# Hybrid block of gated linear recurrence and latent attention with modulated normalisation

A Trainium2 kernel in Tile, and a series of changes to it. Each change is traced through the code, then its result is given.

The kernel normalises and modulates `x` into the split tiles `hTh` and `hTl`, and projects them with three matmuls per product to keep precision. A chunked recurrence (`prep`, `products`, `tmat`, `chain`, `post`) is interleaved by Python generators with the remaining projections, and its results go to `d_y`. Causal attention then runs over four head pairs: `scores` feeds a queue, `drain` calls `turn` and `mix`, and `mix` multiplies the result into a gate tile `yg`. The output stage splits the eight row blocks of both branches, multiplies by `w_out`, adds `x` and normalises. Tiles take slots from tagged pools at their first write, and the scheduler orders every tracked read and write across engines and DMA queues.

## The inputs

The reference program's inputs, by name, type and shape:

~~~text
x: float32 [1, 1024, 1024]
c: float32 [1, 1024]
positions: int32 [1, 1024]
norm_g: float32 [1, 1024]
w_ada: float32 [1, 1024, 3072]
b_ada: float32 [1, 3072]
w_in: float32 [1, 1024, 3360]
w_vmix_down: float32 [0, 1024, 32]
mu_shift: float32 [1, 1664]
mu_vmix: float32 [0, 32]
w0: float32 [1, 512]
w_decay_up: float32 [1, 64, 512]
a0: float32 [1, 512]
w_iclr_up: float32 [1, 64, 512]
v0: float32 [0, 512]
w_vmix_up: float32 [0, 32, 512]
k_k: float32 [1, 512]
k_a: float32 [1, 512]
r_k: float32 [1, 8, 64]
lnx_w: float32 [1, 512]
lnx_b: float32 [1, 512]
q_norm_g: float32 [1, 384]
kv_norm_g: float32 [1, 256]
w_uq: float32 [1, 384, 768]
w_ukv: float32 [1, 256, 1024]
w_out: float32 [1, 1024, 1024]
final_g: float32 [1024]
~~~

## The kernel

This version passes the check below. Parts that the changes do not touch are left out, as marked.

~~~python
import math
from contextlib import ExitStack, contextmanager
import numpy as np
import concourse.bass as bass
import concourse.tile as tile
from concourse import mybir
from concourse._compat import with_exitstack
F32 = mybir.dt.float32
F32R = mybir.dt.float32r
BF16 = mybir.dt.bfloat16
I32 = mybir.dt.int32
AF = mybir.ActivationFunctionType
ALU = mybir.AluOpType
AX = mybir.AxisListType
PSUM = bass.MemoryType.PSUM
DRAM = bass.MemoryType.DRAM
P = 128
S = 1024
D = 1024
NK = D // P
HALF = 512
H = 8
NP = 4
RW = 512
C = 64
NC_ = S // C
O_LORA = 1536
O_GR = 1664
O_CQ = 2176
O_CKV = 2560
O_KR = 2816
O_GM = 2848
EPS = 1e-6
GN_EPS = 64e-5
KAPPA = math.exp(-0.5)
PRIO = 3000
QUICK = (30,100)
BKR = 6
BV = 4
CB = {"GA": 10, "rq": 3, "KB": 2, "ST": 2, "N": 1}
AHEAD = 2
WRAW = 2
PREP = (0, 1, 2, 3, 4, 5, 7)
PROD = (8, 9, 13, 14)
TURN = (2, 3, 4, 5)
TMAT = (11, 13)
STEPS = (16, 16, 24, 24, 24, 24, 24, 24, 24, 24, 9)
RATE = (2.3, 2.3, 2, 2, 2, 2, 2, 2, 1.7, 0.7, 1)
SCALE = 96 ** -0.5
_COLS = [("c", 8), ("norm_g", 8), ("b_shift", 8), ("b_scale", 8), ("mu", 13), ("a0", 4), ("k_k", 4),
         ("k_a", 4), ("r_k", 4), ("lnx_w", 8), ("lnx_b", 8), ("q_g", 3), ("kv_g", 2),
         ("inv", 1), ("sgn", 1), ("hs_a", 1), ("hs_b", 1), ("ones", 1), ("pw", 1)]
_COL = {}
for _n, _k in _COLS:
    _COL[_n] = sum(k for _, k in _COLS[: len(_COL)])
NCOL = sum(k for _, k in _COLS)
_CST = [("ident", 128), ("blk", 128), ("cum", 128), ("m_a", 128), ("m_b", 128), ("caus", 128)]
_CS = {}
for _n, _k in _CST:
    _CS[_n] = (sum(k for _, k in _CST[: len(_CS)]), _k)
NCST = sum(k for _, k in _CST)
@with_exitstack
def hymba_kernel(ctx: ExitStack, tc: tile.TileContext, x, pos, cols, cst, winit, w_ada, b_gate, w_in, w_lora, w0,
                 w_uqn, w_uqr, w_k, w_v, w_out, final_g, out, dbg=None):
    nc = tc.nc
    V, A, G, T, SY = nc.vector, nc.scalar, nc.gpsimd, nc.tensor, nc.sync
    def tap(name, ap):
        if dbg is not None and name in dbg:
            SY.dma_start(dbg[name], ap)
    def pool(stack, name, bufs=1, **kw):
        if kw.get("space") is not DRAM:
            kw["reuse_waits"] = "tile"
        return stack.enter_context(tc.tile_pool(name=name, bufs=bufs, **kw))
    const = pool(ctx, "const")
    dram = pool(ctx, "dram", space=DRAM)
    colt = const.tile([P, NCOL], F32, name="colt")
    SY.dma_start(colt[:], cols)
    cstt = const.tile([P, NCST], F32, name="cstt")
    def col(name, i=0):
        return colt[:, _COL[name] + i: _COL[name] + i + 1]
    def cs(name):
        a, n = _CS[name]
        return cstt[:, a: a + n]
    ident = cs("ident")
    identb = const.tile([P, P], BF16, name="identb")
    causb = const.tile([P, P], BF16, name="causb")
    rs = [const.tile([P, 8], F32, name=f"rs{i}") for i in range(2)]
    d_cos = dram.tile([P, S], F32, name="d_cos")
    d_sin = dram.tile([P, S], F32, name="d_sin")
    d_gate = dram.tile([1, D], F32, name="d_gate")
    d_bv = [dram.tile([P, S], F32, name=f"d_bv{p}") for p in range(NP)]
    d_y = [dram.tile([P, S], F32, name=f"d_y{p}") for p in range(NP)]
    d_gr = [dram.tile([P, S], F32, name=f"d_gr{p}") for p in range(NP)]
    d_gm = [dram.tile([P, S], F32, name=f"d_gm{p}") for p in range(NP)]
    d_c = [dram.tile([P, S], F32, name=f"d_c{p}") for p in range(5)]
    d_kr = dram.tile([2, 32, S], F32, name="d_kr")
    d_n = [dram.tile([32, 32, 32], F32, name=f"d_n{i}") for i in range(8)]
    d_w = [dram.tile([32, 32, 32], F32, name=f"d_w{i}") for i in range(8)]
    d_qr = dram.tile([2, H, 32, S], F32, name="d_qr")
# ... lines 100 to 104 left out
    hTh = [hpool.tile([P, S], F32R, name=f"hTh{k}") for k in range(NK)]
    hTl = [hpool.tile([P, S], F32R, name=f"hTl{k}") for k in range(NK)]
    w_in_r = w_in.rearrange("(k p) n -> p k n", p=P)
    def load_w(c0, m, dst=wpool, nb=4, src=wpool, nr=WRAW):
        parts = []
        for q in range(2):
            ks = slice(q * 4, q * 4 + 4)
            raw = src.tile([P, 4, P], F32, tag="wraw", name="wraw", bufs=nr)
            hi = dst.tile([P, 4, P], F32R, tag="whi", name="whi", bufs=nb - 1)
            lo = dst.tile([P, 4, P], F32R, tag="wlo", name="wlo", bufs=nb - 1)
            SY.dma_start(raw[:, :, :m], w_in_r[:, ks, c0:c0 + m])
            A.copy(hi[:, :, :m], raw[:, :, :m])
            G.tensor_tensor(lo[:, :, :m], raw[:, :, :m], hi[:, :, :m].bitcast(F32), ALU.subtract)
            parts.append((hi, lo))
        return parts
    def mm3(ps, m, w, hsl, k, first, last):
        hi, lo = w[k // 4]
        a, b = hTh[k][:, hsl], hTl[k][:, hsl]
        T.matmul(ps[:m], lhsT=hi[:, k % 4, :m], rhs=a, start=first, stop=False)
        T.matmul(ps[:m], lhsT=hi[:, k % 4, :m], rhs=b, start=False, stop=False)
        T.matmul(ps[:m], lhsT=lo[:, k % 4, :m], rhs=a, start=False, stop=last)
# ... lines 126 to 132 left out
    LW = lwp.tile([P, S], F32, name="LW")
    hpi = lwp.tile([P, 1], F32, name="hpi")
    V.memset(hpi[:], math.pi / 2)
    a0h = lwp.tile([P, 4], F32, name="a0h")
    V.tensor_scalar(a0h[:], colt[:, _COL["a0"]:_COL["a0"] + 4], 0.5, None, ALU.mult)
    kah = lwp.tile([P, 4], F32, name="kah")
    V.tensor_scalar(kah[:], colt[:, _COL["k_a"]:_COL["k_a"] + 4], 0.5, None, ALU.mult)
    kam = lwp.tile([P, 4], F32, name="kam")
    V.tensor_scalar(kam[:], kah[:], -1.0, 1.0, ALU.mult, ALU.add)
    omu = lwp.tile([P, 13], F32, name="omu")
# ... lines 143 to 145 left out
    def etile(nm):
        return evp.tile([P, HALF], F32, tag="e2", name=nm, bufs=3)
    def evac_shift(ti, dest):
        carry = []
        def f(h, ps):
            if dest is None:
                o = etile("pst")
            else:
                o = rkvp.tile([P, HALF], F32, tag="v" if dest[1] == "v" else "kr", name=f"rkv_{dest}_{h}",
                              bufs=BV if dest[1] == "v" else BKR)
                rkv[dest + (h,)] = o
            A.activation(o[:], ps[:], AF.Copy, scale=omu[:, ti:ti + 1])
            V.scalar_tensor_tensor(o[:, 1:], ps[:, 0:HALF - 1], col("mu", ti), o[:, 1:], ALU.mult, ALU.add)
            if h == 0:
                cy = evp.tile([P, 1], F32, tag="cy", name="cy", bufs=4)
                V.tensor_scalar(cy[:], ps[:, HALF - 1:HALF], col("mu", ti), None, ALU.mult)
                carry.append(cy)
            else:
                V.tensor_tensor(o[:, 0:1], o[:, 0:1], carry[0][:], ALU.add)
            if dest is None:
# ... lines 166 to 169 left out
    def evac_gate(dst):
        def f(h, ps):
            tg = etile("tg")
            A.activation(tg[:], ps[:], AF.Tanh, scale=0.5)
            V.scalar_tensor_tensor(tg[:], tg[:], 1.0, ps[:], ALU.add, ALU.mult)
            SY.dma_start(dst[:, h * HALF:(h + 1) * HALF], tg[:])
        return f
    cc = colt[:, _COL["c"]:_COL["c"] + 8]
    csil = const.tile([P, 8], F32, name="csil")
    A.activation(csil[:], cc, AF.Tanh, scale=0.5)
    V.scalar_tensor_tensor(csil[:], csil[:], 1.0, cc, ALU.add, ALU.mult)
    V.tensor_scalar(csil[:], csil[:], 0.5, None, ALU.mult)
    w_ada_r = w_ada.rearrange("(e p) n -> p e n", p=P)
    GROUP = [(O_LORA, evac_shift(12, None)), (RW, evac_shift(4, (0, "k"))), (0, evac_shift(0, (0, "r")))]
    with ExitStack() as s0:
        st = pool(s0, "st0")
        xt = [ch.tile([P, D], F32, tag=t, name=f"xt{i}", bufs=CB[t])
              for i, t in enumerate(("rq", "rq", "rq", "KB", "KB", "ST", "ST", "N"))]
        bs1 = st.tile([P, 8], F32, name="bs1")
        V.tensor_scalar(bs1[:], colt[:, _COL["b_scale"]:_COL["b_scale"] + 8], 1.0, None, ALU.add)
        def load_ada(kt):
            parts = []
            for q in range(4):
                t = ch.tile([P, 2, 2, P], F32, tag="GA", name="wa", bufs=CB["GA"])
                for g in range(2):
                    SY.dma_start(t[:, :, g, :], w_ada_r[:, 2 * q:2 * q + 2, g * D + kt * P:g * D + (kt + 1) * P])
                parts += [t[:, 0], t[:, 1]]
            return parts
        def load_x(i):
            SY.dma_start(xt[i][:], x[i * P:(i + 1) * P, :])
            ss = st.tile([P, 1], F32, tag="ss", name="ss", bufs=8)
            A.activation(hTl[i][:], xt[i][:], AF.Square, accum_out=ss[:])
            V.tensor_scalar(ss[:], ss[:], 1.0 / D, EPS, ALU.mult, ALU.add)
            G.tensor_tensor(ss[:], ss[:], col("pw"), ALU.pow)
            V.tensor_scalar(xt[i][:], xt[i][:], ss[:], None, ALU.mult)
        def modulation(kt):
            w = wa.pop(kt)
            ma = st.tile([P, 2, P], F32, tag="ma", name="ma", bufs=2)
            V.tensor_scalar(ma[:], w[0], csil[:, 0:1], None, ALU.mult)
            for e in range(1, 8):
                V.scalar_tensor_tensor(ma[:], w[e], csil[:, e:e + 1], ma[:], ALU.mult, ALU.add)
            mp = psA.tile([P, 2], F32, tag="rp", name="mp")
            for g in range(2):
                T.matmul(mp[:, g:g + 1], lhsT=ma[:, g, :], rhs=col("ones"), start=True, stop=True)
            sc = st.tile([P, 2], F32, tag="sc", name="sc", bufs=3)
            V.tensor_scalar(sc[:, 0:1], mp[:, 0:1], col("b_shift", kt), None, ALU.add)
            V.tensor_scalar(sc[:, 1:2], mp[:, 1:2], bs1[:, kt:kt + 1], col("norm_g", kt), ALU.add, ALU.mult)
            scs[kt] = sc
        def turn_x(kt, h):
            hs = slice(h * HALF, (h + 1) * HALF)
            sc = scs[kt]
            tp = psA.tile([P, HALF], F32, tag="rp", name="tp")
            for j in range(4):
                T.transpose(tp[:, j * P:(j + 1) * P], xt[h * 4 + j][:, kt * P:(kt + 1) * P], ident)
            hf = st.tile([P, HALF], F32, tag="hf", name="hf", bufs=2)
            A.activation(hf[:], tp[:], AF.Identity, scale=sc[:, 1:2], bias=sc[:, 0:1])
            A.copy(hTh[kt][:, hs], hf[:])
            V.tensor_tensor(hTl[kt][:, hs], hf[:], hTh[kt][:, hs].bitcast(F32), ALU.subtract)
        wa, scs = {}, {}
        wa[0] = load_ada(0)
        for i in range(0, 2):
            load_x(i)
        wa[1] = load_ada(1)
        for i in range(2, 4):
            load_x(i)
        SY.dma_start(cstt[:], cst)
        V.tensor_copy(identb[:], ident)
        V.tensor_copy(causb[:], cs("caus"))
        ws = [load_w(GROUP[0][0], P)]
        ws.append(load_w(GROUP[1][0], P, src=st))
        for i in range(4, 8):
            load_x(i)
        ws.append(load_w(GROUP[2][0], P, st, 3, st))
        acc = [[(psM if m == 0 else psA).tile([P, HALF], F32, tag=t, name=f"acc{m}{h}", bufs=1 if m == 1 else 2)
                for h, t in enumerate(tags)] for m, tags in enumerate((("mm", "mm"), ("rc", "ry"), ("rt", "rt")))]
        seq = [(0, 0), (1, 0), (0, 1), (1, 1)] + [(kt, h) for kt in range(2, NK) for h in range(2)]
        modulation(0)
        turn_x(*seq[0])
        for i, (kt, h) in enumerate(seq):
            if i + 1 < len(seq):
                k2 = seq[i + 1][0]
                if k2 not in scs:
                    modulation(k2)
                    if k2 + 1 < NK:
                        wa[k2 + 1] = load_ada(k2 + 1)
                turn_x(*seq[i + 1])
            for m in range(3):
                mm3(acc[m][h], P, ws[m], slice(h * HALF, (h + 1) * HALF), kt, kt == 0, kt == NK - 1)
        for m in range(3):
            for h in range(2):
                GROUP[m][1](h, acc[m][h])
    for k in range(NK):
        tap(f"hT{k}", hTh[k][:].bitcast(F32))
    tap("LW", LW[:])
    def proj(c0, m, evac):
        def steps(w):
            for h in range(2):
                ps = psM.tile([P, HALF], F32, tag="mm", name="mm")
                for k in range(NK):
                    mm3(ps, m, w, slice(h * HALF, (h + 1) * HALF), k, k == 0, k == NK - 1)
                    if k == NK - 1:
                        evac(h, ps)
                    yield
        return lambda: load_w(c0, m), steps
    def shift_tile(p, nm):
        ti = {"r": 0, "k": 4, "v": 8}[nm] + p
        return proj(ti * P, P, evac_shift(ti, (p, nm)))
    def latent(which, c0, n, base):
        def ev(i):
            def f(h, ps):
# ... lines 280 to 284 left out
                sp = psM.tile([P, 4], F32, tag="mm", name="lps")
                for j in range(4):
                    T.matmul(sp[:, j:j + 1], lhsT=sq[:, j * P:(j + 1) * P], rhs=col("ones"), start=True, stop=True)
                r = rs[which][:, h * 4:h * 4 + 4]
                if i == 0:
                    V.tensor_copy(r, sp[:])
                else:
                    V.tensor_tensor(r, r, sp[:], ALU.add)
                if i == n - 1:
                    V.tensor_scalar(r, r, 1.0 / (n * P), EPS, ALU.mult, ALU.add)
                    G.tensor_tensor(r, r, col("pw").to_broadcast([P, 4]), ALU.pow)
            return f
        return [proj(c0 + i * P, P, ev(i)) for i in range(n)]
    def tables():
        lim = 3.1415925
        for h in range(2):
# ... lines 301 to 304 left out
            V.tensor_copy(ang[:], pi_[:].bitcast(I32))
            V.tensor_scalar(ang[:], ang[:], col("inv"), None, ALU.mult)
            nn = etile("nn")
            V.tensor_scalar(nn[:], ang[:], 1.0 / (2 * math.pi), 12582912.0, ALU.mult, ALU.add)
# ... lines 309 to 317 left out
    def rotate(x, n, hs, dst, tile=None, tabs=None):
        swap = [(i + 16) % 32 for i in range(32)]
        tile = tile or (lambda nm, dt=F32: evp.tile([P, HALF], dt, tag="e2", name=nm, bufs=3))
# ... lines 321 to 337 left out
    def krope():
        def ev(h, ps):
            hs = slice(h * HALF, (h + 1) * HALF)
            kr = etile("kraw")
            A.copy(kr[0:32], ps[0:32])
            rotate(kr, 32, hs, [d_kr[j, :, hs] for j in range(2)])
        return proj(O_KR, 32, ev)
    tm = pool(left, "tm")
    TTs = [ch.tile([P, 8, C], F32, name=f"TT{i}") for i in range(2)]
# ... lines 347 to 349 left out
    def t2(nm, shape=(P, 8, C)):
        return tm.tile(list(shape), F32, tag="t2", name=nm, bufs=5)
    def flat(t):
        return t[:].rearrange("p c t -> p (c t)")
    def prep(un):
# ... lines 355 to 358 left out
        wl = tm.tile([P, P], F32, tag="wl", name="wl", bufs=2)
        SY.dma_start(wl[:], w_lora[:, cp])
        w0b = tm.tile([P, P], F32, tag="w0b", name="w0b", bufs=2)
# ... lines 362 to 365 left out
        ps = psA.tile([P, 4, P], F32, tag="rp", name="zps")
# ... lines 367 to 373 left out
        ps = psA.tile([P, HALF], F32, tag="rp", name="nps")
# ... lines 375 to 377 left out
        rn = tm.tile([P, 8], F32, tag="rn", name="rn", bufs=2)
# ... lines 379 to 381 left out
        ps = psA.tile([P, HALF], F32, tag="rp", name="aps")
# ... lines 383 to 390 left out
        ps = psA.tile([P, 8, C], F32, tag="rp", name="cps")
        for i in range(4):
            T.matmul(flat(ps)[:, i * P:(i + 1) * P], lhsT=z[:, i, :], rhs=cs("cum"), start=True, stop=True)
        E = tm.tile([P, 8, C + 1], F32, tag="E", name="E")
# ... lines 395 to 398 left out
        eL = ch.tile([P, 8], F32, tag="eL", name="eL", bufs=4)
        G.tensor_copy(eL[:], E[:, :, C])
        yield
        ps = psA.tile([P, HALF], F32, tag="rp", name="kps")
# ... lines 403 to 406 left out
        kb = tm.tile([P, 8, 2, C], F32, tag="kb", name="kb", bufs=2)
        rq = ch.tile([P, 8, 2, C], F32, tag="rq", name="rq", bufs=CB["rq"])
# ... lines 409 to 419 left out
        ps = psA.tile([P, HALF], F32, tag="rp", name="bps")
# ... lines 421 to 427 left out
    def products(un, q, s):
        p, h, kb, rq = un["p"], un["h"], un["kb"], un["rq"]
        ps = psA.tile([P, 4, P], F32, tag="rp", name="gps")
# ... lines 431 to 436 left out
        ga = ch.tile([P, 4, P], F32, tag="GA", name="GA", bufs=CB["GA"])
# ... lines 438 to 443 left out
    def alloc_b(un):
        un["KB"] = ch.tile([P, 2, 8, C], F32, tag="KB", name="KB", bufs=CB["KB"])
        un["ST"] = ch.tile([P, 8, 2, C], F32, tag="ST", name="ST", bufs=CB["ST"])
    def turn_kb(un, s):
        ps = psA.tile([P, 8, C], F32, tag="rt", name="tps")
        rows = slice(s * 64, s * 64 + 64)
        for c in range(8):
            T.transpose(ps[:, c, :], un["kb"][rows, c, :, :].rearrange("p a t -> p (a t)"), ident[rows, rows])
        A.activation(un["KB"][:, s], ps[:], AF.Copy, scale=col("hs_b" if s else "hs_a"))
    def turn_v(un, q):
        qs = slice(q * 4, q * 4 + 4)
        ps = psA.tile([64, 4, P], F32, tag="rt", name="vps")
        for i in range(4):
            c = q * 4 + i
            T.transpose(ps[:, i, :], un["v"][:, c * C:(c + 1) * C], ident)
        A.copy(un["ST"][64:128, qs, 0, :], ps[:, :, 0:64])
        A.copy(un["ST"][0:64, qs, 1, :], ps[:, :, 64:128])
    def invert(un):
        i = 2 * un["p"] + un["h"]
        N = ch.tile([P, 32, 32], F32, tag="N", name="N", bufs=CB["N"])
        for q in range(4):
            SY.dma_start(N[q * 32:(q + 1) * 32], d_n[i][:])
        W = ch.tile([P, 8, 32], F32, tag="W", name="W")
        SY.dma_start(W[:].rearrange("p i t -> p (i t)"), winit)
        tp = ch.tile([P, 128], F32, tag="wtmp", name="wtmp")
# ... lines 469 to 477 left out
    def fetch(un):
        i = 2 * un["p"] + un["h"]
        TT = un["TT"] = TTs[un["h"]]
        dw = d_w[i][:].rearrange("(s c b) i j -> s b i c j", s=2, b=2)
        W1 = ch.tile([P, 8, 32], F32, tag="W1", name="W1")
        T1 = un["T1"] = ch.tile([P, 8, 32], F32, tag="T1", name="T1")
        for s in range(2):
            a = s * 64
            SY.dma_start(W1[a:a + 32], dw[s, 0])
            SY.dma_start(TT[a + 32:a + 64, :, 32:64], dw[s, 1])
            SY.dma_start(TT[a:a + 32, :, 0:32], dw[s, 0])
            V.transpose(flat(T1)[a:a + 32], flat(W1)[a:a + 32])
    def tmat(un):
        GA, TT, T1 = un["GA"], un["TT"], un["T1"]
        ps = psA.tile([P, 8, 32], F32, tag="rt", name="y1ps")
        for c in range(8):
            for s in range(2):
                a = s * 64
                T.matmul(ps[a + 32:a + 64, c, :], lhsT=GA[s][c // 4][a:a + 32, c % 4, 32:64], rhs=T1[a:a + 32, c, :],
                         start=True, stop=True)
        Y1 = ch.tile([P, 8, 32], F32, tag="Y1", name="Y1")
        A.mul(Y1[32:64], ps[32:64], -1.0)
        V.tensor_scalar(Y1[96:128], ps[96:128], -1.0, None, ALU.mult)
        yield
        ps = psA.tile([P, 8, 32], F32, tag="rt", name="y2ps")
        for c in range(8):
            for s in range(2):
                a = s * 64
                T.matmul(ps[a:a + 32, c, :], lhsT=Y1[a + 32:a + 64, c, :], rhs=TT[a + 32:a + 64, c, 32:64],
                         start=True, stop=True)
        A.copy(TT[0:32, :, 32:64], ps[0:32])
        V.tensor_copy(TT[64:96, :, 32:64], ps[64:96])
        for q in range(2):
            A.copy(GA[0][q][0:64, :, 0:C], un["rq"][0:64, q * 4:q * 4 + 4, 0, :])
            A.copy(GA[1][q][64:128, :, 0:C], un["rq"][64:128, q * 4:q * 4 + 4, 0, :])
        yield
    @contextmanager
    def quick(un):
        with tc.high_priority(offset=QUICK[un["p"] == NP - 1]):
            yield
    def chain(un, nxt):
        p, h = un["p"], un["h"]
        ST, GA, TT, KB, rq, eL = (un[n] for n in ("ST", "GA", "TT", "KB", "rq", "eL"))
        lo, hi = slice(0, 64), slice(64, 128)
        rows = (lo, hi)
        if h == 0:
            G.memset(ST[0:64, 0, 0, :], 0.0)
            G.memset(ST[64:128, 0, 1, :], 0.0)
        rcs = psA.tile([P, 2, 3, C], F32, tag="rc", name="rc", bufs=1)
        Y = un["Y"] = psA.tile([P, 8, C], F32, tag="ry", name="Y", bufs=1)
        for c in range(8):
            ps = rcs[:, c % 2]
            for s in range(2):
                T.matmul(ps[rows[s], 0, :], lhsT=GA[s][c // 4][:, c % 4, 0:C], rhs=ST[:, c, s, :],
                         start=True, stop=True)
            UV = ch.tile([P, 2, C], F32, tag="UV", name="UV", bufs=3)
            X = ch.tile([P, C], F32, tag="X", name="X", bufs=2)
            last = c == 7 and nxt is None
            with quick(un):
                V.tensor_copy(X[:], ps[:, 0, :])
                G.tensor_copy(UV[hi, 0, :], ST[hi, c, 0, :])
                G.tensor_copy(UV[lo, 1, :], ST[lo, c, 1, :])
                if not last:
                    Sd = ch.tile([P, C], F32, tag="Sd", name="Sd", bufs=2)
                    for s in range(2):
                        G.tensor_scalar(Sd[rows[s]], ST[rows[s], c, s, :], eL[rows[s], c:c + 1], 1.0,
                                        ALU.mult, ALU.mult)
            yield
            for s in range(2):
                T.matmul(ps[rows[s], 1, :], lhsT=TT[rows[s], c, :], rhs=X[rows[s], :], start=True, stop=True)
            with quick(un):
                A.mul(UV[lo, 0, :], ps[lo, 1, :], -1.0)
                V.tensor_scalar(UV[hi, 1, :], ps[hi, 1, :], -1.0, None, ALU.mult)
            yield
            if not last:
                for s in range(2):
                    T.matmul(ps[rows[s], 2, :], lhsT=KB[:, s, c, :], rhs=UV[:, s, :], start=True, stop=True)
                dst, cn = (ST, c + 1) if c < 7 else (nxt["ST"], 0)
                with quick(un):
                    for s in range(2):
                        V.scalar_tensor_tensor(dst[rows[s], cn, s, :], ps[rows[s], 2, :], eL[rows[s], c:c + 1],
                                               Sd[rows[s]], ALU.mult, ALU.add)
            for s in range(2):
                T.matmul(Y[rows[s], c, :], lhsT=GA[s][c // 4][:, c % 4, C:2 * C], rhs=UV[:, s, :],
                         start=True, stop=False)
                T.matmul(Y[rows[s], c, :], lhsT=rq[rows[s], c, 1, :], rhs=ST[rows[s], c, s, :], start=False, stop=True)
            yield
    def post(un):
        p, h, Y = un["p"], un["h"], un["Y"]
        hs = slice(h * HALF, (h + 1) * HALF)
        ys = evp.tile([P, 8, C], F32, tag="p2", name="ys", bufs=2)
        A.copy(ys[:], Y[:])
        s1 = evp.tile([P, 8], F32, tag="s1", name="s1")
# ... lines 571 to 574 left out
        y2 = evp.tile([P, 8, C], F32, tag="p2", name="y2", bufs=2)
        A.activation(y2[:], ys[:], AF.Square)
        s2 = evp.tile([P, 8], F32, tag="s2", name="s2")
        V.tensor_reduce(s2[:], y2[:], AX.X, ALU.add)
        V.tensor_scalar(s2[:], s2[:], 1.0 / C, GN_EPS, ALU.mult, ALU.add)
        G.tensor_tensor(s2[:], s2[:], col("pw").to_broadcast([P, 8]), ALU.pow)
        G.tensor_tensor(ys[:], ys[:], s2[:, :, None].to_broadcast([P, 8, C]), ALU.mult)
        for _ in range(3):
            yield
        for q in range(2):
            last = p == NP - 1 and h == 1
            ps = (psM if last else psA).tile([64, 4, P], F32, tag="mm" if last else "rt", name="ytps")
            for i in range(4):
                T.transpose(ps[:, i, :], ys[:, q * 4 + i, :], ident)
            for s in range(2):
                rows = slice(s * 64, s * 64 + 64)
                A.activation(y2[rows, q * 4:q * 4 + 4, :], ps[:, :, rows], AF.Identity,
                             scale=col("lnx_w", 2 * p + s)[0:64], bias=col("lnx_b", 2 * p + s)[0:64])
            yield
        bv = evp.tile([P, HALF], F32, tag="p2", name="bv", bufs=2)
# ... lines 595 to 597 left out
        gr = evp.tile([P, HALF], F32, tag="p2", name="gr", bufs=2)
        SY.dma_start(gr[:], d_gr[p][:, hs])
        V.tensor_tensor(gr[:], y2f, gr[:], ALU.mult)
        SY.dma_start(d_y[p][:, hs], gr[:])
        yield
    def gate_r(p):
        return proj(O_GR + p * P, P, evac_gate(d_gr[p]))
    def gate_m(p):
        return proj(O_GM + p * P, P, evac_gate(d_gm[p]))
    st2 = ExitStack()
    lat = {}
    def split_to(hi, lo, src, hi_eng="act", lo_eng="dve"):
        if hi_eng == "act":
            A.copy(hi, src)
        else:
            G.tensor_scalar(hi, src, 1.0, 1.0, ALU.mult, ALU.mult)
        (V if lo_eng == "dve" else G).tensor_tensor(lo, src, hi.bitcast(F32), ALU.subtract)
    def load_c(which, n, base, nm):
        chi = [cpool.tile([P, S], F32R, name=f"{nm}h{i}") for i in range(n)]
        clo = [cpool.tile([P, S], F32R, name=f"{nm}l{i}") for i in range(n)]
        for h in range(2):
            hs = slice(h * HALF, (h + 1) * HALF)
            if which:
                ps = psM.tile([P, HALF], F32, tag="mm", name="rps")
                dg = etile("dg")
                for i in range(4):
                    js = slice(i * P, (i + 1) * P)
                    V.tensor_scalar(dg[:, js], ident, rs[1][:, h * 4 + i:h * 4 + i + 1], None, ALU.mult)
                    T.matmul(ps[:, js], lhsT=col("ones").to_broadcast([P, P]), rhs=dg[:, js], start=True, stop=True)
            for i in range(n):
                t = etile("cr")
# ... lines 629 to 633 left out
    def load_up(w, g, n, c0, m, tag, raws, his, bufs=1):
        hi = his.tile([P, n, m], F32R, tag=tag + "h", name=tag + "h", bufs=bufs)
        lo = his.tile([P, n, m], F32R, tag=tag + "l", name=tag + "l", bufs=bufs)
        for k in range(n):
            raw = raws(tag + "r")[:, :m]
            SY.dma_start(raw, w[k * P:(k + 1) * P, c0:c0 + m])
            G.tensor_scalar(raw, raw, col(g, k), 1.0, ALU.mult, ALU.mult)
            split_to(hi[:, k], lo[:, k], raw)
        return hi, lo
    def up(ps, n, w, c0, m, ct, hs):
        hi, lo = w
        chi, clo = ct
        for k in range(n):
            T.matmul(ps, lhsT=hi[:, k, c0:c0 + m], rhs=chi[k][:, hs], start=k == 0, stop=False)
            T.matmul(ps, lhsT=hi[:, k, c0:c0 + m], rhs=clo[k][:, hs], start=False, stop=False)
            T.matmul(ps, lhsT=lo[:, k, c0:c0 + m], rhs=chi[k][:, hs], start=False, stop=k == n - 1)
            if k < n - 1:
                yield
    def load_qk(hp, raws=etile):
        return (load_up(w_k, "kv_g", 2, hp * P, P, "wk", raws, b1), load_up(w_uqn, "q_g", 3, hp * P, P, "wq", raws, b1))
    def heads_qk(hp, w):
        wk, wq = w
        for n, w, ct, dst in ((2, wk, lat["ckv"], KT), (3, wq, lat["cq"], QT)):
            for h in range(2):
                hs = slice(h * HALF, (h + 1) * HALF)
                ps = psM.tile([P, HALF], F32, tag="mm", name="qkps")
# ... lines 660 to 668 left out
    KT, QT = [], []
    def qk_tiles(pool, b):
        KT.append(pool.tile([96, 2, 2, S], F32R, name=f"kt{b}"))
        QT.append(pool.tile([96, 2, 2, S], F32R, name=f"qt{b}"))
        for s in range(2):
            G.dma_start(KT[b][64:96, s], d_kr[:].rearrange("j r t -> r j t"))
    def latents():
        nonlocal cpool, b1
        left.close()
        cpool = pool(st2, "cT")
        b1 = pool(st2, "b1")
        lat["cq"] = load_c(0, 3, 0, "cq")
        yield
        lat["ckv"] = load_c(1, 2, 3, "ckv")
        yield
        lat["wr"] = [load_up(w_uqr, "q_g", 3, 0, P, "wq", etile, b1)]
        yield
    def values():
        nonlocal Vt
        right.close()
        Vt = pool(st2, "vt").tile([P, 8, NP, 2, 2, C], F32R, name="Vt")
        ckv = lat["ckv"]
        with ExitStack() as s2:
            b2 = pool(s2, "b2v")
            def raws(nm):
                return b2.tile([P, HALF], F32, tag="raw", name=nm, bufs=4)
            def qrope(i, h):
                hs = slice(h * HALF, (h + 1) * HALF)
                ps = psM.tile([P, HALF], F32, tag="mm", name="qrps")
                yield from up(ps[:], 3, lat["wr"][i], 0, P, lat["cq"], hs)
                q1 = b2.tile([P, HALF], F32, tag="q1", name="q1", bufs=2)
                A.copy(q1[:], ps[:])
                rotate(q1, P, hs, [d_qr[j, 4 * i:4 * i + 4, :, hs].rearrange("h r t -> (h r) t") for j in range(2)],
                       lambda nm, dt=F32: b2.tile([P, HALF], dt, tag=nm, name=nm, bufs=2), tabs)
                yield
# ... lines 704 to 706 left out
            for d in (d_cos, d_sin):
                tabs.append(b2.tile([P, S], F32, name="tabs", tag="tabs", bufs=2))
                SY.dma_start(tabs[-1][:], d[:])
            yield from qrope(0, 0)
            for i in range(8):
                ps = psM.tile([P, HALF], F32, tag="mm", name="vps")
# ... lines 713 to 733 left out
    def gate_row():
        for q in range(4):
            qs = slice(q * 256, (q + 1) * 256)
            ag = wpool.tile([P, 256], F32, tag="ag", name="ag")
            for e in range(8):
                wg = wpool.tile([P, 256], F32, tag="wg", name="wg", bufs=2)
# ... lines 740 to 746 left out
            gs = wpool.tile([1, 256], F32, tag="gs", name="gs")
            SY.dma_start(gs[:], b_gate[:, qs])
            gp = psM.tile([1, 256], F32, tag="mm", name="gp")
# ... lines 750 to 758 left out
    def filler():
        ws = [tiles[0][0]()]
        gr = gate_row()
        for i, (_, steps) in enumerate(tiles):
# ... lines 763 to 768 left out
            if i == len(tiles) - 1:
                while not turned:
                    yield
                la = latents()
                for j, _ in enumerate(steps(ws[i])):
                    if j % 3 == 0:
                        next(la, None)
                    yield
            else:
                yield from steps(ws[i])
        yield from values()
    def after(n):
        at_ = {}
        def put(j, f):
            at_.setdefault(j, []).append(f)
        if n < 8:
            g = prep(units[n])
# ... lines 786 to 807 left out
    for n in range(11):
        at_ = after(n)
        rec = chain(units[n - 2], units[n - 1] if n % 2 == 0 else None) if 2 <= n < 10 else None
        for j in range(STEPS[n]):
            if rec is not None:
                next(rec, None)
            for f in at_.pop(j, ()):
                f()
            if n == 8 and j == TURN[3]:
                turned.append(1)
            debt += RATE[n]
            while debt >= 1:
# ... lines 820 to 825 left out
    banks_a.close()
    for p in range(NP):
        tap(f"y{p}", d_y[p][:])
        tap(f"gm{p}", d_gm[p][:])
    for p in range(5):
        tap(f"c{p}", d_c[p][:])
    tap("cos", d_cos[:])
    tap("sin", d_sin[:])
    yp_pool = pool(ctx, "yp", side="right")
    yg = {}
    st3 = ExitStack()
    qk_tiles(pool(st3, "qk1", side="right"), 1)
    at = pool(st3, "at", 2, side="right")
    psB = pool(banks, "psB", space=PSUM)
    rss = b1.tile([P, 8], F32, name="rss")
    V.tensor_scalar(rss[:], rs[0][:], SCALE, None, ALU.mult)
    rsn = b1.tile([P, 8], F32, name="rsn")
    V.tensor_scalar(rsn[:], rs[0][:], -SCALE, None, ALU.mult)
    PTs = {}
    def scores(hp, s, i):
        qh, ql = (QT[hp % 2][:, s, j] for j in range(2))
        kh, kl = (KT[hp % 2][:, s, j] for j in range(2))
        n = (i + 1) * P
        qs = slice(i * P, (i + 1) * P)
        sp = psB.tile([P, S], F32, tag="s", name="sp", bufs=2)
        for a in range(0, n, HALF):
            e = min(n, a + HALF)
            lastp = e == n
            T.matmul(sp[:, a:e], lhsT=qh[:, qs], rhs=kh[:, a:e], start=True, stop=False)
            T.matmul(sp[:, a:e], lhsT=qh[:, qs], rhs=kl[:, a:e], start=False, stop=False)
            T.matmul(sp[:, a:e], lhsT=ql[:, qs], rhs=kh[:, a:e], start=False, stop=not lastp)
            if lastp:
                T.matmul(sp[:, n - P:n], lhsT=identb[:], rhs=causb[:], start=False, stop=True)
        mx = at.tile([P, 1], F32, tag="mx", name="mx", bufs=4)
        V.reduce_max(mx[:], sp[:, 0:n], axis=AX.X)
        V.tensor_scalar(mx[:], mx[:], rsn[:, i:i + 1], None, ALU.mult)
        pr = at.tile([P, S], F32, tag="pr", name="pr", bufs=3)
        sm = at.tile([P, 1], F32, tag="sm", name="sm", bufs=4)
# ... lines 864 to 867 left out
    def turn(hp, s, i, pr):
        g, b = i // 2, i % 2
        if b == 0:
            PTs[hp, s, g] = [[at.tile([P, 4, 256], F32R, tag=f"PT{w}", name=f"PT{w}", bufs=3) for w in "hl"]
                             for _ in range(0, i + 2, 4)]
        bs = slice(b * P, (b + 1) * P)
        for j0 in range(0, i + 1, 4):
            m = min(4, i + 1 - j0)
            th, tl = PTs[hp, s, g][j0 // 4]
            tp = psB.tile([P, 4, P], F32, tag="tp", name="tp", bufs=2)
            for j in range(m):
# ... lines 879 to 881 left out
    def mix(hp, s, g):
        nj = 2 * g + 2
        yp = yg[hp]
        PT = PTs.pop((hp, s, g))
        op = psM.tile([P, 256], F32, tag="mm", name="op")
        for j in range(nj):
            a = P if j == nj - 1 else 0
            th, tl = PT[j // 4]
            lw = Vt[:, j, hp, s, :, :].rearrange("p a d -> p (a d)")
            T.matmul(op[:, a:256], lhsT=lw, rhs=th[:, j % 4, a:256], start=j == 0, stop=False)
            T.matmul(op[:, a:256], lhsT=lw, rhs=tl[:, j % 4, a:256], start=False, stop=j == nj - 1)
# ... lines 893 to 895 left out
        oc = evp.tile([P, 256], F32, tag="p2", name="oc", bufs=2)
        A.copy(oc[main], op[rest])
        V.tensor_tensor(oc[main], op[main], oc[main], ALU.add)
        G.tensor_tensor(yp[main, gs], oc[main], yp[main, gs], ALU.mult)
        if g == 3 and s == 1 and hp < 2:
            SY.dma_start(d_gm[hp][:], yp[:])
    def attend(hp):
        yg[hp] = yp_pool.tile([P, S], F32, name=f"yg{hp}", tag="yg", bufs=2)
        SY.dma_start(yg[hp][:], d_gm[hp][:])
        for s in range(2):
            for i in range(8):
                queue.append((hp, s, i, scores(hp, s, i)))
                if len(queue) > AHEAD:
                    drain()
    def drain():
        hp, s, i, pr = queue.pop(0)
        turn(hp, s, i, pr)
        if i % 2:
            mix(hp, s, i // 2)
    queue = []
    for hp in range(NP):
        if hp + 1 < NP:
            for _ in heads_qk(hp + 1, load_qk(hp + 1)):
                pass
        with tc.high_priority(offset=PRIO):
            attend(hp)
    with tc.high_priority(offset=PRIO):
        while queue:
            drain()
    st3.close()
    st2.close()
    banks.close()
    for p in range(NP):
        tap(f"yg{p}", (yg[p] if p > 1 else d_gm[p])[:])
    o1 = pool(ctx, "o1")
    psC = pool(ctx, "psC", 8, space=PSUM)
    gb = o1.tile([P, D], F32, name="gb")
    SY.dma_start(gb[:], d_gate[:].to_broadcast([P, D]))
    fg = o1.tile([P, D], F32, name="fg")
    SY.dma_start(fg[:], final_g.to_broadcast([P, D]))
    yh = [o1.tile([P, S], F32R, name=f"yh{k}") for k in range(8)]
    yl = [o1.tile([P, S], F32R, name=f"yl{k}") for k in range(8)]
    wo = {}
    for n in range(2):
        for k in range(8):
            if n == 0:
                if k < 6:
                    yr = o1.tile([P, S], F32, tag="yr", name="yr", bufs=2)
                    SY.dma_start(yr[:], (d_y[k] if k < 4 else d_gm[k - 4])[:])
                else:
                    yr = yg[k - 4]
                for h in range(2):
                    hs = slice(h * HALF, (h + 1) * HALF)
                    split_to(yh[k][:, hs], yl[k][:, hs], yr[:, hs])
            raw = o1.tile([P, HALF], F32, tag="wor", name="wor", bufs=2)
            SY.dma_start(raw[:], w_out[k * P:(k + 1) * P, n * HALF:(n + 1) * HALF])
            G.tensor_tensor(raw[:], raw[:], gb[:, n * HALF:(n + 1) * HALF], ALU.mult)
            hi = o1.tile([P, HALF], F32R, tag="woh", name="woh", bufs=10)
            lo = o1.tile([P, HALF], F32R, tag="wol", name="wol", bufs=10)
            split_to(hi[:], lo[:], raw[:])
            wo[n, k] = (hi, lo)
    def omm(ps, n, k, i, first, last):
        ts_ = slice(i * P, (i + 1) * P)
        hi, lo = wo[n, k]
        T.matmul(ps, lhsT=yh[k][:, ts_], rhs=hi[:], start=first, stop=False)
        T.matmul(ps, lhsT=yh[k][:, ts_], rhs=lo[:], start=False, stop=False)
        T.matmul(ps, lhsT=yl[k][:, ts_], rhs=hi[:], start=False, stop=last)
    pso = [psC.tile([P, HALF], F32, tag="po", name="po") for _ in range(8)]
# ... lines 964 to 967 left out
    for i in range(8):
        xr = o1.tile([P, D], F32, tag="xr", name="xr", bufs=8)
        SY.dma_start(xr[:], x[i * P:(i + 1) * P, :])
        xo.append(xr)
        V.tensor_tensor(xr[:, 0:HALF], xr[:, 0:HALF], pso[i][:], ALU.add)
    for i in range(8):
        ps = psC.tile([P, HALF], F32, tag="po", name="po")
# ... lines 975 to 978 left out
        jk = o1.tile([P, D], F32, tag="jk", name="jk", bufs=1)
        ss = o1.tile([P, 1], F32, tag="oss", name="oss", bufs=2)
        A.activation(jk[:], xr[:], AF.Square, accum_out=ss[:])
        V.tensor_scalar(ss[:], ss[:], 1.0 / D, EPS, ALU.mult, ALU.add)
        G.tensor_tensor(ss[:], ss[:], col("pw"), ALU.pow)
        V.scalar_tensor_tensor(xr[:], xr[:], ss[:], fg[:], ALU.mult, ALU.mult)
        SY.dma_start(out[i * P:(i + 1) * P, :], xr[:])
def _layout(inputs):
    f = {k: np.asarray(v) for k, v in inputs.items()}
    def c(v):
        return np.ascontiguousarray(v)
    def colpack(v):
        return v.reshape(-1, P).T
    def two(v):
        return np.repeat(v.reshape(H, 1, 64), 2, axis=1).reshape(-1)
# ... lines 994 to 1001 left out
    parts["inv"] = np.tile(inv.astype(np.float32), 8)
    parts["sgn"] = np.tile(np.repeat(np.array([-1.0, 1.0], np.float32), 16), 4)
    parts["hs_a"] = half
    parts["hs_b"] = half[::-1]
    parts["ones"] = np.ones(P, np.float32)
    parts["pw"] = np.full(P, -0.5, np.float32)
    cols = c(np.concatenate([colpack(parts[n]) for n, _ in _COLS], axis=1).astype(np.float32, copy=False))
# ... lines 1009 to 1033 left out
def kernel(**inputs):
    import concourse.bacc as _bacc
    from concourse.bass_utils import run_bass_kernel_spmd as _run
    arrays = _layout(inputs)
    nc = _bacc.Bacc("TRN2", target_bir_lowering=False, num_devices=1)
    args = [nc.dram_tensor(f"in_{n}", a.shape, mybir.dt.from_np(a.dtype), kind="ExternalInput").ap()
            for n, a in arrays.items()]
    out = nc.dram_tensor("out_0", (S, D), F32, kind="ExternalOutput").ap()
    with tile.TileContext(nc) as tc:
        hymba_kernel(tc, *args, out)
    r = _run(nc, [{f"in_{n}": a for n, a in arrays.items()}], core_ids=[0])
    return r.results[0]["out_0"].reshape(1, S, D)
~~~

## The check

Each version is built for the chip and then run in the instruction-level simulator with its race detector on. The run must end, and the outputs must be finite and agree with the reference within bounds. A version can fail by a data race (a PSUM bank conflict among them), a semaphore race, a deadlock, NaN or inf, wrong values, a read of memory that it has not written, or a refusal by the build. The simulator fills memory that was never written with NaN and refuses most reads of bytes that still belong to an earlier tile. Tile gives a tile its slot at its first write; tiles of one tag take their slots in the order in which the code first writes them, while other ready work may be reordered; a deadlock over slots is found when the kernel is built.

## Change 1, to the kernel above

~~~diff
--- before.py
+++ after.py
@@ -38,7 +38,7 @@
 BKR = 6
 BV = 4
 CB = {"GA": 10, "rq": 3, "KB": 2, "ST": 2, "N": 1}
-AHEAD = 2
+AHEAD = 3
 WRAW = 2
 PREP = (0, 1, 2, 3, 4, 5, 7)
 PROD = (8, 9, 13, 14)
@@ -76,6 +76,7 @@
     colt = const.tile([P, NCOL], F32, name="colt")
     SY.dma_start(colt[:], cols)
     cstt = const.tile([P, NCST], F32, name="cstt")
+    SY.dma_start(cstt[:], cst)
     def col(name, i=0):
         return colt[:, _COL[name] + i: _COL[name] + i + 1]
     def cs(name):
~~~

The change raises `AHEAD` from 2 to 3 and adds a load of `cstt` from `cst` right after its allocation, keeping the later load. Two things are to be checked: whether the fourth `pr` tile in flight can get one of the tag's three slots from work that does not wait on it, and whether every read of `cstt` is ordered against both loads.

`attend` drains only when `len(queue) > AHEAD`, so the fourth `scores` call now stands before the first `turn`. Tag `pr` has `bufs=3`; the fourth tile's first write waits for the first tile's last read. That read is in `turn(hp, s, i, pr)`, which receives only its own item's tile and writes `tp` and `PT` tiles. The waiting call holds one of the two slots of `sp`'s tag `s`, a tag that `turn` and `mix` never use, and `mx` and `sm` have `bufs=4`. `turn` is therefore ready work, runs ahead and frees the slot. The three items left over from one pair are drained early in the next `attend`, so the `d_gm[0]` store still precedes the first write of `yg[2]`.

Both `cstt` loads copy `cst`, which nothing writes. The Trainium skill's DMA page says that one queue does not order two DMAs; here the tracked write-after-write makes the second load wait for the first's completion. `V.tensor_copy(identb[:], ident)` and the later printed reads wait for the second load. Both places hold.

Verdict: it passes the check.

Result: the version passed the check.

## Change 2, to the kernel above

~~~diff
--- before.py
+++ after.py
@@ -926,7 +926,7 @@
     st2.close()
     banks.close()
     for p in range(NP):
-        tap(f"yg{p}", (yg[p] if p > 1 else d_gm[p])[:])
+        tap(f"yg{p}", yg[p][:])
     o1 = pool(ctx, "o1")
     psC = pool(ctx, "psC", 8, space=PSUM)
     gb = o1.tile([P, D], F32, name="gb")
@@ -939,9 +939,9 @@
     for n in range(2):
         for k in range(8):
             if n == 0:
-                if k < 6:
+                if k < 4:
                     yr = o1.tile([P, S], F32, tag="yr", name="yr", bufs=2)
-                    SY.dma_start(yr[:], (d_y[k] if k < 4 else d_gm[k - 4])[:])
+                    SY.dma_start(yr[:], d_y[k][:])
                 else:
                     yr = yg[k - 4]
                 for h in range(2):
~~~

The output stage now takes the gated rows of all four `yg` tiles directly from SBUF, where it formerly reloaded the first two from `d_gm`. Two things are to be checked: whether `yg[0]` and `yg[1]` still own their slots of the two-buffer tag `yg` when `split_to` reads them, and whether the last multiply of `mix` into each tile is ordered before that read.

Tag `yg` has `bufs=2`. `attend(0)` and `attend(1)` take both slots through `SY.dma_start(yg[hp][:], d_gm[hp][:])`, and `attend(2)` writes a third tile. A slot returns after its tile's last read. With `yr = yg[k - 4]` now reached at `k` 4 and 5, that read is a `split_to` of the output stage.

`split_to` writes `yh` and `yl` in `o1`, opened after `st3.close()` and `st2.close()`. The printed `o1` tiles take 160 KiB per partition of about 208 KiB usable (the Trainium skill's SBUF page), so they lie over closed pools: `Vt` is 32 KiB, the `KT` and `QT` tiles 64, `at` 36. Pairs 2 and 3 still need those. Pair 2 stops at `G.tensor_tensor(yp[main, gs], oc[main], yp[main, gs], ALU.mult)` without `yg[2]`: `oc` fills two `p2` slots, then three `PT` and three `pr` slots fill, and `scores` stops.

Attention waits for a `yg` slot, the slot for `split_to`, and `split_to` for attention's bytes. The multiply-before-read order is tracked, but that read is never reached: a deadlock.

Verdict: it deadlocks.

Result: the version deadlocked.

~~~text
DeadlockException: Deadlock detected!
Tile yg2_8228 (needed by I-8229, InstDMACopy from kernel.py::904) is waiting for a slot of tag 'yg' of pool 'yp' (bufs=2); all of that tag's slots are held by yg0_7073, yg1_7624.
Tile oc_8487 (needed by I-8488, InstTensorCopy from kernel.py::897) is waiting for a slot of tag 'p2' of pool 'evp' (bufs=2); all of that tag's slots are held by oc_8351, oc_8411.
Tile op_8606 (needed by I-8607, InstMatmult from kernel.py::891) is waiting for a slot of tag 'mm' of pool 'psM' (bufs=2); all of that tag's slots are held by op_8474, op_8548.
Tile PTh_8693 (needed by I-8704, InstTensorCopy from kernel.py::880) is waiting for a slot of tag 'PTh' (without tag= or offset=, a tile's tag is its name) of pool 'at' (bufs=3); all of that tag's slots are held by PTh_8582, PTh_8631, PTh_8691.
[cut]
~~~

## Change 3, to the kernel above

~~~diff
--- before.py
+++ after.py
@@ -34,7 +34,8 @@
 GN_EPS = 64e-5
 KAPPA = math.exp(-0.5)
 PRIO = 3000
-QUICK = (30,100)
+QUICK = 30
+MAD = 5
 BKR = 6
 BV = 4
 CB = {"GA": 10, "rq": 3, "KB": 2, "ST": 2, "N": 1}
@@ -206,11 +207,14 @@
             w = wa.pop(kt)
             ma = st.tile([P, 2, P], F32, tag="ma", name="ma", bufs=2)
             V.tensor_scalar(ma[:], w[0], csil[:, 0:1], None, ALU.mult)
-            for e in range(1, 8):
+            for e in range(1, MAD):
                 V.scalar_tensor_tensor(ma[:], w[e], csil[:, e:e + 1], ma[:], ALU.mult, ALU.add)
+            for e in range(MAD, 8):
+                G.tensor_scalar(w[e], w[e], csil[:, e:e + 1], 1.0, ALU.mult, ALU.mult)
             mp = psA.tile([P, 2], F32, tag="rp", name="mp")
             for g in range(2):
-                T.matmul(mp[:, g:g + 1], lhsT=ma[:, g, :], rhs=col("ones"), start=True, stop=True)
+                for i, m in enumerate(w[MAD:] + [ma]):
+                    T.matmul(mp[:, g:g + 1], lhsT=m[:, g, :], rhs=col("ones"), start=i == 0, stop=i == 8 - MAD)
             sc = st.tile([P, 2], F32, tag="sc", name="sc", bufs=3)
             V.tensor_scalar(sc[:, 0:1], mp[:, 0:1], col("b_shift", kt), None, ALU.add)
             V.tensor_scalar(sc[:, 1:2], mp[:, 1:2], bs1[:, kt:kt + 1], col("norm_g", kt), ALU.add, ALU.mult)
@@ -227,16 +231,13 @@
             V.tensor_tensor(hTl[kt][:, hs], hf[:], hTh[kt][:, hs].bitcast(F32), ALU.subtract)
         wa, scs = {}, {}
         wa[0] = load_ada(0)
-        for i in range(0, 2):
-            load_x(i)
-        wa[1] = load_ada(1)
-        for i in range(2, 4):
+        for i in range(4):
             load_x(i)
         SY.dma_start(cstt[:], cst)
         V.tensor_copy(identb[:], ident)
         V.tensor_copy(causb[:], cs("caus"))
-        ws = [load_w(GROUP[0][0], P)]
-        ws.append(load_w(GROUP[1][0], P, src=st))
+        ws = [load_w(GROUP[0][0], P), load_w(GROUP[1][0], P, src=st)]
+        wa[1] = load_ada(1)
         for i in range(4, 8):
             load_x(i)
         ws.append(load_w(GROUP[2][0], P, st, 3, st))
@@ -512,8 +513,8 @@
             A.copy(GA[1][q][64:128, :, 0:C], un["rq"][64:128, q * 4:q * 4 + 4, 0, :])
         yield
     @contextmanager
-    def quick(un):
-        with tc.high_priority(offset=QUICK[un["p"] == NP - 1]):
+    def quick():
+        with tc.high_priority(offset=QUICK):
             yield
     def chain(un, nxt):
         p, h = un["p"], un["h"]
@@ -533,7 +534,7 @@
             UV = ch.tile([P, 2, C], F32, tag="UV", name="UV", bufs=3)
             X = ch.tile([P, C], F32, tag="X", name="X", bufs=2)
             last = c == 7 and nxt is None
-            with quick(un):
+            with quick():
                 V.tensor_copy(X[:], ps[:, 0, :])
                 G.tensor_copy(UV[hi, 0, :], ST[hi, c, 0, :])
                 G.tensor_copy(UV[lo, 1, :], ST[lo, c, 1, :])
@@ -545,7 +546,7 @@
             yield
             for s in range(2):
                 T.matmul(ps[rows[s], 1, :], lhsT=TT[rows[s], c, :], rhs=X[rows[s], :], start=True, stop=True)
-            with quick(un):
+            with quick():
                 A.mul(UV[lo, 0, :], ps[lo, 1, :], -1.0)
                 V.tensor_scalar(UV[hi, 1, :], ps[hi, 1, :], -1.0, None, ALU.mult)
             yield
@@ -553,7 +554,7 @@
                 for s in range(2):
                     T.matmul(ps[rows[s], 2, :], lhsT=KB[:, s, c, :], rhs=UV[:, s, :], start=True, stop=True)
                 dst, cn = (ST, c + 1) if c < 7 else (nxt["ST"], 0)
-                with quick(un):
+                with quick():
                     for s in range(2):
                         V.scalar_tensor_tensor(dst[rows[s], cn, s, :], ps[rows[s], 2, :], eL[rows[s], c:c + 1],
                                                Sd[rows[s]], ALU.mult, ALU.add)
@@ -832,7 +833,7 @@
     tap("cos", d_cos[:])
     tap("sin", d_sin[:])
     yp_pool = pool(ctx, "yp", side="right")
-    yg = {}
+    yg = [yp_pool.tile([P, S], F32, name=f"yg{p}") for p in range(NP)]
     st3 = ExitStack()
     qk_tiles(pool(st3, "qk1", side="right"), 1)
     at = pool(st3, "at", 2, side="right")
@@ -897,10 +898,7 @@
         A.copy(oc[main], op[rest])
         V.tensor_tensor(oc[main], op[main], oc[main], ALU.add)
         G.tensor_tensor(yp[main, gs], oc[main], yp[main, gs], ALU.mult)
-        if g == 3 and s == 1 and hp < 2:
-            SY.dma_start(d_gm[hp][:], yp[:])
     def attend(hp):
-        yg[hp] = yp_pool.tile([P, S], F32, name=f"yg{hp}", tag="yg", bufs=2)
         SY.dma_start(yg[hp][:], d_gm[hp][:])
         for s in range(2):
             for i in range(8):
~~~

The change moves three modulation products to GpSimd with the sum in PSUM, loads `wa[1]` later, uses one `QUICK` offset, and gives `yg` four tiles without the store to `d_gm`. Two things are to be checked: whether the four matmuls per column of `mp` sum all eight terms, and whether `d_gm[0]` and `d_gm[1]` hold the gated rows when `yr` loads them.

With `MAD = 5`, `ma` gathers terms 0 to 4 on VectorE, and GpSimd scales `w[5]`, `w[6]` and `w[7]` in place in SBUF. `w[MAD:] + [ma]` is four operands, so `i` runs 0 to 3: `start=i == 0` opens the sum and `stop=i == 8 - MAD` closes it at 3. Column 1 opens after column 0 is complete, and the Trainium skill's PSUM page says that a group's first matmul clears written-bits, not data. All eight terms are summed.

`d_gm[p]` is first filled by `evac_gate(d_gm[p])`, which stores the gate alone. `attend` loads it into `yg[hp]`, and `mix` multiplies the attention result into that SBUF tile. The diff deletes `SY.dma_start(d_gm[hp][:], yp[:])`, the only line that carried the product back.

The output stage still takes `k` 4 and 5 from `(d_y[k] if k < 4 else d_gm[k - 4])[:]`. It therefore reads the bare gates of pairs 0 and 1; their products stay unread in `yg[0]` and `yg[1]`. Four of eight attention heads are missing from the output, so its values are wrong.

Verdict: it gives wrong values.

Result: the version gave wrong values.

~~~text
output 0 (1, 1024, 1024): relative error 7.708e-02 (under 2e-2 is asked for); farthest at (0, 283, 282): -205.2024383544922 for -135.00112915039062
~~~
